# A change to a kernel

A Trainium2 kernel in Tile. Each change is traced through the code before it is run; then its result is given, and at the end why.

## The inputs

From the reference program:

~~~python
D_MODEL = 1024
BATCH = 1
SEQ = 512
DEPTH = 2
MEM_LEN = 256
HEAD_DIM = 64
N_SB_HEADS = 8
N_FOX_HEADS = 8
N_MEM_HEADS = 4
MEM_HEAD_DIM = 128
SB_W = N_SB_HEADS * HEAD_DIM
FOX_W = N_FOX_HEADS * HEAD_DIM
MEM_W = N_MEM_HEADS * MEM_HEAD_DIM
N_BRANCH = 3
IN_W = 3 * SB_W + 3 * FOX_W + N_FOX_HEADS + MEM_W
D_FF = ((8 * D_MODEL // 3 + 127) // 128) * 128
Q_BLOCK = 128
RMS_EPS = 1e-6
kernel_name = 'hybrid_sb_fox_mem_macaron'
_drawn_inputs = setup_inputs
def setup_inputs(seed: int = 0) -> dict:
    key = jax.random.key(seed)
    ks = jax.random.split(key, 32)
    L = DEPTH
    def w(k, shape, fan_in):
        return jax.random.normal(k, shape, jnp.float32) * (fan_in ** -0.5)
    def gain(k, shape):
        return 1.0 + 0.05 * jax.random.normal(k, shape, jnp.float32)
    return {
        'x': jax.random.normal(ks[0], (BATCH, SEQ, D_MODEL), jnp.float32),
        'mem': jax.random.normal(ks[1], (BATCH, MEM_LEN, D_MODEL), jnp.float32),
        'ffn1_pre_g': gain(ks[2], (L, D_MODEL)),
        'ffn1_post_g': gain(ks[3], (L, D_MODEL)),
        'ffn1_w_gate': w(ks[4], (L, D_MODEL, D_FF), D_MODEL),
        'ffn1_w_up': w(ks[5], (L, D_MODEL, D_FF), D_MODEL),
        'ffn1_w_down': w(ks[6], (L, D_FF, D_MODEL), D_FF),
        'mix_pre_g': gain(ks[7], (L, D_MODEL)),
        'mix_post_g': gain(ks[8], (L, D_MODEL)),
        'w_in': w(ks[9], (L, D_MODEL, IN_W), D_MODEL),
        'b_forget': 2.0 + 0.5 * jax.random.normal(ks[10], (L, N_FOX_HEADS), jnp.float32),
        'mem_norm_g': gain(ks[11], (D_MODEL,)),
        'w_mem_kv': w(ks[12], (L, D_MODEL, 2 * MEM_W), D_MODEL),
        'w_gate': w(ks[13], (L, D_MODEL, N_BRANCH * D_MODEL), D_MODEL),
        'b_gate': 0.02 * jax.random.normal(ks[14], (L, N_BRANCH * D_MODEL), jnp.float32),
        'w_br_sb': w(ks[15], (L, SB_W, D_MODEL), SB_W),
        'w_br_fox': w(ks[16], (L, FOX_W, D_MODEL), FOX_W),
        'w_br_mem': w(ks[17], (L, MEM_W, D_MODEL), MEM_W),
        'w_out': w(ks[18], (L, D_MODEL, D_MODEL), D_MODEL),
        'ffn2_pre_g': gain(ks[19], (L, D_MODEL)),
        'ffn2_post_g': gain(ks[20], (L, D_MODEL)),
        'ffn2_w_gate': w(ks[21], (L, D_MODEL, D_FF), D_MODEL),
        'ffn2_w_up': w(ks[22], (L, D_MODEL, D_FF), D_MODEL),
        'ffn2_w_down': w(ks[23], (L, D_FF, D_MODEL), D_FF),
    }
def setup_inputs(seed=0):
    import zlib
    import numpy as np
    out = dict(_drawn_inputs(seed))
    spreads = {}
    factors = {'mem_norm_g': 5.854, 'b_gate': 7.169}
    for name, (base, spread) in spreads.items():
        noise = np.random.default_rng([zlib.crc32(name.encode()), seed]).standard_normal(out[name].shape)
        drawn = base * np.exp(spread * noise) if base else spread * noise
        out[name] = __import__('jax').numpy.asarray(drawn.astype(out[name].dtype))
    for name, factor in factors.items():
        out[name] = (out[name] * factor).astype(out[name].dtype)
    return out
~~~

## The kernel

This version passes the check below. Parts that the changes do not touch are left out, as marked.

~~~python
import itertools
from contextlib import ExitStack, contextmanager
import concourse.bass as bass
import concourse.tile as tile
from concourse import mybir
from concourse.masks import make_identity
from concourse._compat import with_exitstack
F32 = mybir.dt.float32
F32R = mybir.dt.float32r
BF16 = mybir.dt.bfloat16
AF = mybir.ActivationFunctionType
ALU = mybir.AluOpType
AX = mybir.AxisListType
PSUM = bass.MemoryType.PSUM
P = 128
# ... lines 16 to 45 left out
):
    nc = tc.nc
    _, S, D = x.shape
    M = mem.shape[1]
    L = w_in.shape[0]
    NT = S // P
    ND = D // P
    MT = M // P
# ... lines 54 to 58 left out
    NF = 22
    FC = 8
    NC = 2
# ... lines 62 to 65 left out
    sb = ctx.enter_context(tc.tile_pool(name="sb", bufs=1))
# ... lines 67 to 79 left out
        return sb.tile([P, S], F32, tag="f32t", bufs=5, name=name)
    BUFS = {"u": 2, "v": 6, "q": 2, "k": 2, "o": 8, "tri": 2, "raw": 2, "rs": 1, "cs": 1, "wh": 4, "wl": 4, "f": 4}
    def stile(shape, tag, name, dt=F32R):
        return sb.tile(shape, dt, tag=tag, bufs=BUFS[tag], name=name)
    def blk(tag, name):
        return stile([P, 2, S], tag, name)
    def pbank(tag, name):
        return ps.tile([P, S], F32, tag=tag, bufs=4, name=name)
# ... lines 88 to 91 left out
    def vectors():
# ... lines 93 to 127 left out
        at = next(k for k in reversed(range(len(traced))) if traced[k] is mark or traced[k].name == mark.name) + 1
# ... lines 129 to 136 left out
    HALVES = (slice(0, S // 2), slice(S // 2, S))
    FULL = slice(0, S)
    def split(h_ap, l_ap, src, scale=None, later=False):
        if scale is None:
            both = [nc.scalar.copy(h_ap, src)]
            make = lambda: nc.vector.tensor_tensor(l_ap, src, h_ap.bitcast(F32), ALU.subtract)
        else:
            both = [nc.scalar.activation(h_ap, src, AF.Copy, scale=scale)]
            make = lambda: nc.vector.scalar_tensor_tensor(l_ap, src, scale, h_ap.bitcast(F32), ALU.mult, ALU.subtract)
        if later:
            return make
        both.append(make())
        if Q.pinned:
            for ins in both:
                tc.keep_in_program_order(ins)
# ... lines 152 to 155 left out
    def sigmoid_neg(t, z, bias):
        log1p_exp(t, z, bias=bias)
        nc.vector.scalar_tensor_tensor(t, z, bias, t, ALU.add, ALU.max)
        nc.scalar.activation(t, t, AF.Exp, scale=-1.0)
    def mm3(pt, lh, ll, rh, rl, start, stop, free=False):
        nc.tensor.matmul(pt, lh, rh, start=start, stop=False, skip_group_check=free)
        nc.tensor.matmul(pt, lh, rl, start=False, stop=False, skip_group_check=free)
        nc.tensor.matmul(pt, ll, rh, start=False, stop=stop, skip_group_check=free)
    def gemm(pt, units, m, act, ks=None):
        last = sum(un.nk for un in units) - 1
        for un in units:
            for k in range(un.nk):
                kk = un.k0 + k
                if ks is not None and kk not in ks:
                    continue
                c = slice(m * P, (m + 1) * P)
                ah, al = act(kk)
                mm3(pt, un.h[:, k, c], un.l[:, k, c], ah, al, kk == 0, kk == last)
                yield 3 * pt.shape[1] * PE_US
    def quad_act(ts):
        return lambda k, c=FULL: (ts[k // 4][:, k % 4, 0, c], ts[k // 4][:, k % 4, 1, c])
    def list_act(ts):
        return lambda k, c=FULL: (ts[k][:, 0, c], ts[k][:, 1, c])
    PE_US = 1 / 2370.0
    class Unit:
        def __init__(self, src, k0, nk, c0, ncol, name, scale=None):
            self.tags, self.place = ("wh", "wl"), "raw"
            self.src, self.k0, self.nk, self.c0, self.ncol, self.name, self.scale = src, k0, nk, c0, ncol, name, scale
# ... lines 184 to 195 stand in the diff
        def load(self):
            if self.h is not None:
                return
            self.fetch()
            self.split_from(self.raw[:])
# ... lines 201 to 208 stand in the diff
            if isinstance(self.tags, str):
                both = stile([P, 2] + shape[1:], self.tags, "w_" + self.name)
                self.h, self.l = both[:, 0], both[:, 1]
            else:
                self.h = stile(shape, self.tags[0], "wh_" + self.name)[:]
# ... lines 214 to 227 stand in the diff
                                     .rearrange("(k p) c -> p k c", p=P))
        def fetch(self):
            if self.fetched:
# ... lines 231 to 270 stand in the diff
        def get(self, *key):
            if key not in self.got:
                self.got[key] = self.make(*key)
# ... lines 274 to 285 stand in the diff
            self.jobs.append((units, run, ready))
            return len(self.jobs)
        def step(self, limit):
            while True:
                if self.gen is None:
                    if self.at >= limit:
                        return None
                    units, run, ready = self.jobs[self.at]
                    if ready is not None and not ready():
# ... lines 295 to 299 left out
                    self.gen = run()
                for us_ in self.gen:
                    self.since += us_
                    return us_
                self.gen = None
                self.at += 1
                self.since = 0.0
        def load_ahead(self, n=AHEAD):
            ahead, i = 0, self.at + 1
            while i < len(self.jobs) and ahead < n:
                for un in self.jobs[i][0]:
# ... lines 311 to 314 left out
        def load_next(self, n):
            for units, _, _ in self.jobs[self.at + 1:]:
                for un in units:
                    if un.h is None:
                        if n == 0:
                            return
                        un.load()
                        n -= 1
        def fetch_ahead(self):
# ... lines 324 to 332 stand in the diff
        def past(self, n, us_, limit):
            self.until(n)
            while self.at == n and self.since < us_ and self.step(limit) is not None:
                pass
        def spawn(self, chain):
            self.chains.append([self.t, chain])
        def weave(self, chain, limit, must=0):
            self.chains, self.t = [], 0.0
            if chain is not None:
                self.spawn(chain)
            while self.chains or self.at < must:
                c = min(self.chains, key=lambda c: c[0]) if self.chains else None
                if c is not None and c[0] <= self.t:
                    kind, us_ = next(c[1], (None, 0.0))
                    if kind is None:
                        self.chains.remove(c)
                    elif kind == "pe":
                        self.t += us_
                    else:
                        c[0] = self.t + us_
                    continue
                dt = self.step(limit)
                if dt is not None:
                    self.t += dt
                else:
                    assert self.chains or self.at >= must
                    self.t = max([self.t] + [min(c[0] for c in self.chains)] if self.chains else [self.t])
    Q = Queue()
    hT = []
    hsave = nc.dram_tensor("hsave", (NT, P, D), F32, kind="Internal").ap()
    HF = (slice(0, S), slice(S, D))
    FULL_D = slice(0, D)
    def new_h(name):
        hT[:] = [stile([P, D], "o", f"h{name}_{t}", F32) for t in range(NT)]
    assert D == 32 * 32
    RS = -16.0
    def rstd(st, a, b=None):
        s, m, y, w = st[:, a:a + 1], st[:, 3:4], st[:, 4:5], st[:, 5:6]
        if b is None:
            nc.scalar.activation(y, s, AF.Ln, bias=eps_t[:])
            nc.vector.tensor_scalar(m, s, D * EPS, None, ALU.add)
        else:
            nc.vector.tensor_scalar(m, s, st[:, b:b + 1], D * EPS, ALU.add, ALU.add)
            nc.scalar.activation(y, m, AF.Ln)
        nc.scalar.activation(y, y, AF.Exp, scale=-0.5)
# ... lines 378 to 380 left out
    class Sub:
        def __init__(self, name, g_post, g_pre, half, tag, slack=0.0):
            self.slack = slack
            self.name, self.g_post, self.g_pre, self.half, self.tag = name, g_post, g_pre, half, tag
            self.done, self.us = set(), []
        def ready(self, tiles):
            return lambda: self.done.issuperset(tiles)
        def begin(self):
            self.fs = [stile([P, D], "f", f"f{self.name}_{t}", F32) for t in range(NT)]
        def gains(self, quick=False):
            if quick:
                ones, rows = tmp("ones")[0:1, 0:P], [tmp(f"grow{hf}")[0:1] for hf in range(2)]
# ... lines 393 to 404 left out
            self.sf, self.sh = ([sb.tile([P, 6], F32, tag="ns" + x, bufs=NT, name=f"n{x}{self.name}_{t}")
                                 for t in range(NT)] for x in "fh")
        def squared(self, src, st, a, junk):
            nc.scalar.activation(junk, src, AF.Square, accum_out=st[:, a:a + 1])
        def scaled(self, dst, src, hf):
            c = RS * (0.5 if self.half else 1.0)
            nc.vector.scalar_tensor_tensor(dst, src, c, self.gp[:, HF[hf]], ALU.mult, ALU.mult)
        def alloc(self):
            if not self.us:
                self.us = [stile([P, 4, 2, S], "u", f"us_{self.name}_{i}") for i in range(2)]
# ... lines 415 to 418 left out
        def residual(self, t):
            r = rstd(self.sf[t], 0, 1)
            f, h = self.fs[t], hT[t]
            if self.g_pre is None:
                for c in HF:
                    nc.vector.scalar_tensor_tensor(h[:, c], f[:, c], r, h[:, c], ALU.mult, ALU.add)
                    nc.sync.dma_start(out[0, t * P:(t + 1) * P, c], h[:, c])
            else:
                nc.vector.scalar_tensor_tensor(h[:], f[:], r, h[:], ALU.mult, ALU.add)
                self.squared(h[:], self.sh[t], 0, f[:])
        def normed(self, t, parts=(FULL_D,)):
            r = rstd(self.sh[t], 0)
            for c in parts:
                nc.vector.scalar_tensor_tensor(self.fs[t][:, c], hT[t][:, c], r, self.gq[:, c], ALU.mult, ALU.mult)
        def turned(self, t):
            self.alloc()
            ts_ = slice(t * P, (t + 1) * P)
            for hf in range(2):
                pt = pbank("z", f"ut{self.name}_{t}_{hf}")
# ... lines 438 to 440 left out
                split(self.us[hf][:, :, 0, ts_], self.us[hf][:, :, 1, ts_],
                      pt[:].rearrange("p (e q) -> p e q", e=4), scale=RS)
            self.done.add(t)
        def chain(self, t):
            self.residual(t)
            if self.g_pre is not None:
                yield ("wait", W_H)
                self.normed(t)
                yield ("wait", W_U[t] + self.slack)
# ... lines 450 to 471 stand in the diff
        def halved(f, ug, uu, half):
            if half == 0:
                st["p"] = [pbank("mm", f"p{x}{name}_{f + m}") for x in "gu" for m in range(2)]
            else:
                Q.hold, Q.pinned = False, True
                Q.load_ahead()
                Q.pinned = False
            c = HALVES[half]
            for uns, pts in ((ug, st["p"][:2]), (uu, st["p"][2:])):
                for low in (False, True):
                    for un in uns:
                        for k, (m, pt) in itertools.product(range(un.nk), enumerate(pts)):
                            kk, cols = un.k0 + k, slice(m * P, (m + 1) * P)
                            wh, wl = un.h[:, k, cols], un.l[:, k, cols]
                            ah, al = act(kk, c)
                            if low:
                                nc.tensor.matmul(pt[:, c], wh, al, start=False, stop=False, skip_group_check=True)
                                nc.tensor.matmul(pt[:, c], wl, ah, start=False, stop=kk == ND - 1, skip_group_check=True)
                            else:
                                nc.tensor.matmul(pt[:, c], wh, ah, start=kk == 0, stop=False, skip_group_check=True)
                            yield (1 + low) * S // 2 * PE_US
# ... lines 493 to 507 stand in the diff
                nc.vector.tensor_tensor(f, f, pt, ALU.add)
                return f
            s = tmp(f"f{name}_{t}")
            nc.vector.tensor_tensor(s[:], f, pt, ALU.add)
            return s[:]
        def first_factor(ci, n):
            a = lambda i, j: hr[2 * ci + j][:, :, HALVES[i]]
            nm = f"{name}_{ci}_{n}"
            h, l = (stile([P, FC // 2, S // 2], "v", f"a{x}{nm}")[:] for x in "hl")
            if n == 2:
                st["s", ci] = stile([P, FC // 2, S // 2], "v", f"as{nm}", F32)[:]
            s = st.get(("s", ci))
            if n == 2:
                nc.vector.tensor_tensor(s, a(1, 0), a(1, 1), ALU.add)
            elif n == 3:
                nc.vector.tensor_tensor(s, s, a(0, 0), ALU.subtract)
            elif n == 4:
                nc.vector.tensor_tensor(s, a(0, 1), s, ALU.subtract)
# ... lines 526 to 535 stand in the diff
            if n < 6:
                first_factor(ci, n + 1)
            if n in (0, 1, 2):
                st["b", SUM[n]] = [pbank("z", f"pd{name}_{ci}_{n}_{e}") for e in range(2)]
            pts = st["b", SUM[n]]
            h, l = st["a", ci, n]
            opens, ends = n in (0, 1, 2), n in (1, 4, 6)
            for un in uns:
                for k in range(un.nk):
                    kk = un.k0 + k
                    for e in range(2):
                        c = slice(e * P, (e + 1) * P)
                        mm3(pts[e][:], h[:, kk, c], l[:, kk, c], un.h[:, k], un.l[:, k], opens and kk == 0,
                            ends and kk == FC // 2 - 1, free=True)
                        yield 3 * S * PE_US
            i, hf = TO[n]
            for e in range(2):
                f = dst.fs[2 * i + e][:, HF[hf]]
                if ci == 0 and n in (0, 2, 3, 6):
                    nc.scalar.copy(f, pts[e][:])
# ... lines 556 to 603 stand in the diff
        def tiles(uns, hf, ts, done=None):
            pts = [pbank("mm", f"p{name}_{hf}_{t}") for t in ts]
            for un in uns:
                for k in range(un.nk):
                    kk = un.k0 + k
                    for t, pt in zip(ts, pts):
                        ah, al = act(kk, slice(t * P, (t + 1) * P))
                        mm3(pt[:], ah, al, un.h[:, k], un.l[:, k], kk == 0, kk == ktiles - 1)
                        yield 3 * S * PE_US
                if done is not None:
                    done()
            last = len(ts) == 1
            for t, src in [(t, emit(t, hf, pt[:], last)) for t, pt in zip(ts, pts)]:
                dst.result(t, hf, src)
        def late(uns, hf, t):
            Q.hold = True
            ends = t == NT - 1 and not marks["next"][0]
            yield from tiles(uns, hf, (t,), (lambda: Q.load_next(1)) if ends else None)
            Q.spawn(dst.chain(t))
            if ends:
                Q.hold = False
        uns = [[Unit(w, k, 2, hf * S, S, f"{name}_{i}_{k}") for k in range(0, ktiles, 2)] for i, hf in enumerate((0, 1, 0))]
        def first():
            for un in uns[1] + marks["next"][0]:
                un.load()
            if before is not None:
                before()
            dst.gains()
            yield from tiles(uns[0], 0, PAIRS[0])
        def second():
            again = iter(uns[2])
            yield from tiles(uns[1], 1, PAIRS[1], lambda: next(again).load())
        Q.add(uns[0], first)
        marks["next"] = [], []
        marks["late"] = Q.add([], lambda: iter(()))
        for t in PAIRS[0]:
            Q.add(uns[1] if t == 0 else [], lambda t=t: late(uns[1], 1, t))
        Q.add(marks["next"][0], second)
        for t in PAIRS[1]:
            marks["end"] = Q.add(uns[2] if t == 2 else marks["next"][1], lambda t=t: late(uns[2], 0, t))
    mem_rstd = cst.tile([P, MT, 2], F32, name="mem_rstd")
    def mem_norm(l, mn):
        mn[:] = [stile([P, ND, M], "tri", f"mn{l}_{i}") for i in range(2)]
        raws = []
        for t in range(MT):
            raw = stile([P, D], "v", f"mraw{l}_{t}", F32)
            nc.sync.dma_start(raw[:], mem[0, t * P:(t + 1) * P, :])
            if l == 0:
                ss = mem_rstd[:, t]
                nc.scalar.activation(mn[t][:, 0:D // M], raw[:].rearrange("p (a b) -> p a b", b=M), AF.Square,
                                     accum_out=ss[:, 0:1])
                nc.vector.tensor_scalar(ss[:, 0:1], ss[:, 0:1], 1.0 / D, EPS, ALU.mult, ALU.add)
                nc.scalar.activation(ss[:, 1:2], ss[:, 0:1], AF.Ln)
                nc.scalar.activation(ss[:, 1:2], ss[:, 1:2], AF.Exp, scale=-0.5)
                nc.vector.tensor_scalar(ss[:, 0:1], ss[:, 0:1], ss[:, 1:2], None, ALU.mult)
                nc.vector.tensor_scalar(ss[:, 0:1], ss[:, 0:1], ss[:, 1:2], None, ALU.mult)
                nc.vector.tensor_scalar(ss[:, 0:1], ss[:, 0:1], -0.5, 1.5, ALU.mult, ALU.add)
                nc.vector.tensor_scalar(ss[:, 1:2], ss[:, 1:2], ss[:, 0:1], None, ALU.mult)
            nc.vector.tensor_scalar(raw[:], raw[:], mem_rstd[:, t, 1:2], None, ALU.mult)
            raws.append(raw)
        yield 0.0
        for i in range(ND // 2):
            pt = pbank("z", f"mt{l}_{i}")
            for j in range(2):
                for t in range(MT):
                    nc.tensor.transpose(pt[:, j * M + t * P:j * M + (t + 1) * P],
                                        raws[t][:, (2 * i + j) * P:(2 * i + j + 1) * P], ident[:])
            for j in range(2):
                d = 2 * i + j
                src = pt[:, j * M:(j + 1) * M]
                nc.scalar.activation(mn[0][:, d], src, AF.Copy, scale=memg[:, d:d + 1])
                nc.vector.scalar_tensor_tensor(mn[1][:, d], src, memg[:, d:d + 1],
                                               mn[0][:, d].bitcast(F32), ALU.mult, ALU.subtract)
            yield 0.45
    def mem_kv(l, mn, ks, vs):
# ... lines 679 to 686 left out
        def values(c, un):
            vt = stile([P, 2, MT, 256], "v", f"mv{l}_{c}")
            pt = yield from vproj(un, mact, range(MT), f"pmv{l}_{c}")
            split(vt[:, 0].rearrange("p t c -> p (t c)"), vt[:, 1].rearrange("p t c -> p (t c)"), pt[:])
            vs.append(vt)
# ... lines 692 to 694 left out
        un = [wpair(w_mem_kv[l], ND, 512 + c * 256, f"mv{l}_{c}") for c in range(2)]
        Q.add(un[0], lambda: values(0, un[0]))
        return lambda: Q.add(un[1], lambda: values(1, un[1]))
    def vproj(units, act, tiles, name):
        pt = pbank("mm", name)
        for i, t in enumerate(tiles):
            o = pt[:, i * 256:(i + 1) * 256]
            ts_ = slice(t * P, (t + 1) * P)
            for un in units:
                for k in range(un.nk):
                    ah, al = act(un.k0 + k)
                    first = i == 0 and un.k0 + k == 0
# ... lines 707 to 712 left out
        t = stile([P, 1 + 2 * TRIW // P, P], "tri", name)
        nc.gpsimd.memset(t[:, 0].bitcast(F32), 0.0)
        return t
    def tri_part(t, part, kt, lo=0):
# ... lines 717 to 721 left out
        r, rl, _ = HEAD_ROWS[j]
# ... lines 723 to 732 left out
    def transposed(ptile, name):
        tri = tri_tile("pt" + name)
# ... lines 735 to 740 left out
    def stick_head(q, k, vts, pj, j, ot, name):
# ... lines 742 to 746 left out
        for i in reversed(range(NT)):
# ... lines 748 to 759 left out
            back = t[:, w - 1::-1]
# ... lines 761 to 772 left out
        r, ro, _ = HEAD_ROWS[j]
# ... lines 774 to 780 left out
    def fox_head(q, k, vts, pj, j, qk, ot, name, ahead):
# ... lines 782 to 794 left out
            st = sb.tile([P, 2], F32, tag="st", bufs=8, name=f"st{name}_{i}")
# ... lines 796 to 803 left out
        tri = transposed(ptile, name)
# ... lines 805 to 809 left out
    def mem_head(q, ks, vs, hd, ot, name, begun):
        scale = P ** -0.5
        pts = []
        for i2 in range(NT // 2):
            pz = pbank("z", f"z{name}_{i2}")
            for e in range(2):
                i = 2 * i2 + e
                qs = slice(i * P, (i + 1) * P)
                kk = ks[hd // 2]
# ... lines 819 to 836 left out
        tri = stile([P, 2, MT * S], "tri", "pt" + name)
# ... lines 838 to 869 left out
        cs = stile([P, S], "cs", f"cs{l}")
# ... lines 871 to 875 left out
    def mixing(l, src, ks, vs, rest, dst):
        act = lambda k, c=FULL: quad_act(src.us)(k, c)
        st, marks = {}, {}
# ... lines 879 to 886 left out
        def v_gates(br, c, un):
            st["fl"] = sb.tile([P, NT, NH], F32, tag="fl", bufs=1, name=f"fl{l}")
            for t in range(NT):
# ... lines 890 to 893 left out
                for un1 in un:
                    for k in range(un1.nk):
                        kk = un1.k0 + k
# ... lines 897 to 909 left out
        def proj(key, un, scale):
            nm = f"{key[0]}{l}_{key[1]}_{key[2]}"
# ... lines 912 to 943 left out
        def merge(br, w_br, dp, apart=False):
            ug = wpair(w_gate[l], ND, br * D + dp * 256, f"wg{l}_{br}_{dp}", scale=-1.0)
            ub = wpair(w_br[l], NP, dp * 256, f"wb{l}_{br}_{dp}")
            gate = {}
            def sigmoid(m):
                d = 2 * dp + m
                nm = f"{l}_{br}_{d}"
                pg = pbank("mm", "pg" + nm)
# ... lines 952 to 954 left out
            def run():
# ... lines 956 to 958 left out
                for m in range(2):
                    d = 2 * dp + m
                    nm = f"{l}_{br}_{d}"
# ... lines 962 to 989 left out
        marks[heads[0]] = len(Q.jobs)
        for i, (br, _) in enumerate(heads):
# ... lines 992 to 1008 left out
        down(w_out[l], ND, lambda k, c=FULL: list_act(st["ms"])(k, c), lambda t, hf, pt, last: pt, f"wo{l}", dst, marks, reload)
        def run():
# ... lines 1011 to 1014 left out
            def mems():
# ... lines 1016 to 1019 left out
                def part(g):
                    for kind, us_ in g:
                        yield (kind, us_)
                        if kind == "wait":
                            return
                gen = head(0)
                yield from part(gen)
                for i in range(NMH):
# ... lines 1028 to 1030 left out
                    for kind, us_ in gen:
                        if kind == "wait" and i + 1 == NMH:
# ... lines 1033 to 1036 left out
                    gen = following
# ... lines 1038 to 1067 left out
    subs = [Sub("x", None, (0, 0), False, "k")]
# ... lines 1069 to 1073 left out
        for _ in range(n):
            tc.keep_in_program_order(nc.tensor.matmul(wps[:], wsb[:, 0:P], wsb[:, 0:S], start=True, stop=True))
    def begin():
        sub = subs[0]
        new_h("x")
        Q.hold = True
# ... lines 1080 to 1083 left out
        ug = Q.jobs[0][0]
        for un in ug[2:]:
            un.place = "v"
        for un in ug[:2]:
            un.fetch()
        nc.sync.dma_start(hT[2][:], x[0, 2 * P:3 * P, :])
        for un in ug[2:]:
# ... lines 1091 to 1095 left out
        def turn(t, hf):
# ... lines 1097 to 1101 left out
            lows[t, hf] = split(sub.us[hf][:, :, 0, ts_], sub.us[hf][:, :, 1, ts_],
                                pt[:].rearrange("p (e q) -> p e q", e=4), scale=RS, later=True)
        def stats(t):
            sub.squared(hT[t][:], sub.sh[t], 0, sub.fs[t][:])
            return rstd(sub.sh[t], 0)
        def scaled(t, hf, r):
            nc.vector.scalar_tensor_tensor(sub.fs[t][:, HF[hf]], hT[t][:, HF[hf]], r, sub.spread[hf][:], ALU.mult, ALU.mult)
        with in_order(nc.scalar, nc.vector):
# ... lines 1110 to 1116 left out
            low0 = ug[0].split_from(ug[0].raw[:], later=True)
# ... lines 1118 to 1121 left out
            low1 = ug[1].split_from(ug[1].raw[:], later=True)
# ... lines 1123 to 1125 left out
            ug[0].loaded()
# ... lines 1127 to 1129 left out
            ug[1].loaded()
# ... lines 1131 to 1133 left out
            for un in ug[2:]:
                un.load()
            for pt, c in zip(sub.spread, HF):
                nc.scalar.copy(sub.gq[:, c], pt[:])
            sub.squared(hT[3][:], sub.sh[3], 0, sub.fs[3][:])
            sub.normed(3)
        sub.done.update((0, 1))
        for t, us_ in ((2, 6.5), (3, 3.2)):
# ... lines 1142 to 1147 stand in the diff
    wps, wsb = pbank("z", "warm"), tmp("warm").bitcast(BF16)
    nc.vector.memset(wsb[:, 0:S], 0.0)
    mc = None
# ... lines 1151 to 1157 stand in the diff
            Q.weave(begin(), ma["first"])
            more_constants()
        else:
            for part, units in zip(mc["next"], (ma["early"][:2], ma["early"][2:])):
                part.extend(units)
# ... lines 1163 to 1169 stand in the diff
    boundary(mc, mc["end"], mc["end"])
_INS = ['x', 'mem', 'ffn1_pre_g', 'ffn1_post_g', 'ffn1_w_gate', 'ffn1_w_up', 'ffn1_w_down',
        'mix_pre_g', 'mix_post_g', 'w_in', 'b_forget', 'mem_norm_g', 'w_mem_kv', 'w_gate', 'b_gate',
        'w_br_sb', 'w_br_fox', 'w_br_mem', 'w_out',
        'ffn2_pre_g', 'ffn2_post_g', 'ffn2_w_gate', 'ffn2_w_up', 'ffn2_w_down']
def kernel(**inputs):
    import numpy as _np
    import concourse.bacc as _bacc
# ... lines 1178 to 1180 left out
    for name in _INS:
        a = _np.ascontiguousarray(inputs[name])
        arrays[f"in_{name}_dram"] = a
        args.append(nc.dram_tensor(f"in_{name}_dram", a.shape, mybir.dt.from_np(a.dtype), kind="ExternalInput").ap())
    args.append(nc.dram_tensor("out_0_dram", (1, 512, 1024), F32, kind="ExternalOutput").ap())
# ... lines 1186 to 1189 left out
~~~

## The check

Each version is built for the chip and then run in the instruction-level simulator with its race detector on. The run must end, and the outputs must be finite and agree with the reference within bounds. A version can fail by a data race, a semaphore race, a deadlock, NaN or inf, wrong values, a read of memory that it has not written, or a refusal by the build. The simulator fills memory that was never written with NaN and refuses most reads of bytes that still belong to an earlier tile. Tile gives a tile its slot at its first write; tiles of one tag take their slots in the order in which the code first writes them, while other ready work may be reordered; a deadlock over slots is found when the kernel is built. The race detector takes semaphore waits and drains, with what follows from them, as order. Queue order serves between TensorE's matmuls and transposes, except in the row-tile case below; on another engine it does not order a compute instruction's write after an earlier compute instruction's read, whatever the distance. It also counts as data races, when nothing orders them, two engines on one PSUM bank and 32-partition quadrant, reads included; two matmuls from different row tiles of one tiling mode into one bank and quadrant; and two Pool instructions in which different Q7 cores both read or both write the same 16 partitions, the cores being counted from each operand's start partition. A wait on an engine's compute instruction covers its earlier compute instructions. Most reads of SBUF or PSUM bytes last written under another tensor's name are refused, padding included.

## Change 1, to the kernel above

~~~diff
--- before.py
+++ after.py
@@ -184,12 +184,10 @@
             self.h = self.raw = None
         def waits(self):
             return self.raw is None and self.h is None
-        def ring(self):
-            return self.place == "raw"
         def fetch(self):
             if not self.waits():
                 return
-            Q.fetched += self.ring()
+            Q.took(self.place, 1)
             self.raw = stile([P, self.nk, self.ncol], self.place, "raw_" + self.name, F32)
             nc.sync.dma_start(self.raw[:], self.src[self.k0 * P:(self.k0 + self.nk) * P, self.c0:self.c0 + self.ncol]
                               .rearrange("(k p) c -> p k c", p=P))
@@ -201,8 +199,7 @@
             self.loaded()
         def loaded(self):
             self.raw = None
-            if self.ring():
-                Q.fetched -= 1
+            Q.took(self.place, -1)
             Q.fetch_ahead()
         def split_from(self, raw, **how):
             shape = [P, self.nk, self.ncol]
@@ -214,14 +211,12 @@
                 self.l = stile(shape, self.tags[1], "wl_" + self.name)[:]
             return split(self.h, self.l, raw, scale=self.scale, **how)
     class BlockUnit(Unit):
-        BLOCKS = ((0, 0), (1, 0), (0, 0), None, None, (0, 1), (1, 0))
-        def __init__(self, n, src, rows, k0, nk, ncol, keep, name):
+        BLOCKS = ((0, 0), (1, 0), (0, 0), (1, 1), (1, 1), (0, 0), (1, 0))
+        def __init__(self, n, src, rows, k0, nk, ncol, keep, name, place="raw"):
             super().__init__(src, k0, nk, 0, ncol, name)
-            self.n, self.rows, self.keep, self.fetched = n, rows, keep, False
+            self.n, self.rows, self.keep, self.fetched, self.place = n, rows, keep, False, place
         def waits(self):
             return not self.fetched
-        def ring(self):
-            return self.BLOCKS[self.n] is not None
         def block(self, dst, b):
             r = (b[0] * self.rows + self.k0) * P
             return nc.sync.dma_start(dst, self.src[r:r + self.nk * P, b[1] * self.ncol:(b[1] + 1) * self.ncol]
@@ -231,40 +226,22 @@
                 return
             self.fetched = True
             if self.n == 2:
-                tc.keep_in_program_order(self.block(self.keep.get(0, self.k0), (0, 1)))
-            if self.n == 3:
-                tc.keep_in_program_order(self.block(self.keep.get(1, self.k0), (1, 1)))
-            if self.ring():
-                Q.fetched += 1
-                self.raw = stile([P, self.nk, self.ncol], "raw", "raw_" + self.name, F32)
-                self.block(self.raw[:], self.BLOCKS[self.n])
+                tc.keep_in_program_order(self.block(self.keep.get(self.k0), (0, 1)))
+            Q.took(self.place, 1)
+            self.raw = stile([P, self.nk, self.ncol], self.place, "raw_" + self.name, F32)
+            self.block(self.raw[:], self.BLOCKS[self.n])
         def load(self):
             if self.h is not None:
                 return
             self.fetch()
-            t = self.keep.get(0, self.k0) if self.n >= 2 else None
-            b = self.keep.get(1, self.k0) if self.n >= 3 else None
-            if self.n < 2:
-                src = self.raw[:]
-            elif self.n == 2:
-                nc.vector.tensor_tensor(t, t, self.raw[:], ALU.subtract)
-                src = t
-            elif self.n == 3:
-                nc.vector.tensor_tensor(t, b, t, ALU.subtract)
-                src = t
-            elif self.n == 4:
-                src = b
-            elif self.n == 5:
-                nc.vector.tensor_tensor(b, b, self.raw[:], ALU.subtract)
-                src = b
-            else:
-                nc.vector.tensor_tensor(t, t, self.raw[:], ALU.subtract)
-                src = t
+            src = raw = self.raw[:]
+            if self.n in (2, 3, 5, 6):
+                t = self.keep.get(self.k0)
+                src = raw if self.n == 5 else t
+                a, b = (t, raw) if self.n in (2, 5) else (raw, t)
+                nc.vector.tensor_tensor(src, a, b, ALU.subtract)
             self.split_from(src)
-            if self.ring():
-                self.raw = None
-                Q.fetched -= 1
-            Q.fetch_ahead()
+            self.loaded()
     class Keep:
         def __init__(self, make):
             self.make, self.got = make, {}
@@ -274,12 +251,13 @@
             return self.got[key]
     def wpair(src, ktiles, c0, name, scale=None):
         return [Unit(src, k, min(4, ktiles - k), c0, 256, f"{name}_{k}", scale) for k in range(0, ktiles, 4)]
+    RINGS = {"raw": BUFS["raw"], "o": 2}
     class Queue:
         AHEAD = 4
         def __init__(self):
             self.jobs, self.at, self.gen, self.hold = [], 0, None, False
             self.chains, self.t = [], 0.0
-            self.fetched = 0
+            self.fetched = {place: 0 for place in RINGS}
             self.pinned = False
             self.since = 0.0
         def add(self, units, run, ready=None):
@@ -324,9 +302,12 @@
             for units, _, _ in self.jobs[self.at:]:
                 for un in units:
                     if un.waits():
-                        if un.ring() and self.fetched == BUFS["raw"]:
+                        if un.place in RINGS and self.fetched[un.place] == RINGS[un.place]:
                             return
                         un.fetch()
+        def took(self, place, n):
+            if place in RINGS:
+                self.fetched[place] += n
         def until(self, n):
             while self.at < n and self.step(n) is not None:
                 pass
@@ -450,22 +431,29 @@
                 self.turned(t)
                 yield ("pe", 0.9)
     W_H, W_U = 4.8, (8.0, 7.0, 6.5, 6.5)
-    def ffn(l, src, wg, wu, wd, dst, name, spare, aside=None):
+    NG = 2
+    ORDER = (0, 2, 1, 3, 4, 5, 6)
+    SUM = (0, 1, 2, 0, 2, 0, 0)
+    TO = ((0, 0), (0, 0), (1, 1), (0, 1), (0, 1), (1, 1), (1, 0))
+    park = [nc.dram_tensor(f"park{i}", (NT, P, D), F32, kind="Internal").ap() for i in range(2 * L)]
+    def ffn(l, src, wg, wu, wd, dst, name, spare, parked, plan, aside=None):
         hid, st = {}, {}
         hr = {}
+        f0 = NC * FC
         tags = ["q"] * 2 + ["o"] * 4
         act = lambda k, c=FULL: quad_act(src.us)(k, c)
+        def hidden_rows(i):
+            if i not in hr:
+                hr[i] = stile([P, FC // 2, S], ("k", "tri")[2 * i // FC], f"hr{name}_{i}", F32)
+            return hr[i]
         def hidden(f, pg, pu):
             s = tmp(f"s{name}_{f}")
             nc.scalar.activation(s[:], pg[:], AF.Silu)
-            if f < NC * FC:
-                i = 2 * f // FC
-                if f % (FC // 2) == 0:
-                    hr[i] = stile([P, FC // 2, S], ("k", "tri")[f // FC], f"hr{name}_{i}", F32)
-                nc.vector.tensor_tensor(hr[i][:, f % (FC // 2)], pu[:], s[:], ALU.mult)
+            if f < f0:
+                nc.vector.tensor_tensor(hidden_rows(2 * f // FC)[:, f % (FC // 2)], pu[:], s[:], ALU.mult)
                 return
             nc.vector.tensor_tensor(s[:], pu[:], s[:], ALU.mult)
-            hid[f] = blk(tags[f - NC * FC], f"hid{name}_{f}")
+            hid[f] = blk(tags[f - f0], f"hid{name}_{f}")
             split(hid[f][:, 0], hid[f][:, 1], s[:])
             if f == NF - 1:
                 tc.keep_in_program_order(nc.scalar.preload_act_table_set("natural_log_exp_and_others"))
@@ -493,15 +481,123 @@
             if half == 1:
                 for m in range(2):
                     hidden(f + m, st["p"][m], st["p"][2 + m])
-        def gates(f, ug):
-            st[f] = [pbank("mm", f"pg{name}_{f + m}") for m in range(2)]
-            for m in range(2):
+                leave()
+        def leave():
+            if parked is not None:
+                for t in range(NT):
+                    nc.sync.dma_start(parked[t], hT[t][:])
+        def back():
+            new_h(f"f{name}")
+            for t in range(NT):
+                if parked is not None:
+                    nc.sync.dma_start(hT[t][:], parked[t])
+                else:
+                    nc.sync.dma_start(hT[t][:], x[0, t * P:(t + 1) * P, :])
+        def gates(f, ug, ms=range(2)):
+            if ms[0] == 0:
+                st[f] = [pbank("mm", f"pg{name}_{f + m}") for m in range(2)]
+            for m in ms:
                 yield from gemm(st[f][m][:], ug, m, act)
-        def ups(f, uu):
-            for m in range(2):
+        def ups(f, uu, ms=range(2)):
+            for m in ms:
                 pu = pbank("mm", f"pu{name}_{f + m}")
                 yield from gemm(pu[:], uu, m, act)
                 hidden(f + m, st[f][m], pu)
+        def block(i, j, part):
+            return src.us[j][:, :, part, HALVES[i]]
+        def sums():
+            whole = lambda nm: stile([P, 4, S // 2], "f", nm + name, F32)[:]
+            tt = nc.vector.tensor_tensor
+            def fp32(i, j):
+                t = whole(f"x{i}{j}")
+                tt(t, block(i, j, 0).bitcast(F32), block(i, j, 1).bitcast(F32), ALU.add)
+                return t
+            def pair(n, t):
+                h, l = (stile([P, 4, S // 2], "o" if n == 4 else "v", f"u{x}{name}_{n}")[:] for x in "hl")
+                split(h, l, t)
+                st["u", n] = h, l
+            x21 = fp32(1, 0)
+            s = fp32(1, 1)
+            yield
+            tt(s, x21, s, ALU.add)
+            pair(2, s)
+            yield
+            x11 = fp32(0, 0)
+            tt(s, s, x11, ALU.subtract)
+            pair(3, s)
+            yield
+            tt(x11, x11, x21, ALU.subtract)
+            tt(s, block(0, 1, 0).bitcast(F32), s, ALU.subtract)
+            tt(s, s, block(0, 1, 1).bitcast(F32), ALU.add)
+            yield
+            pair(4, s)
+            yield
+            pair(5, x11)
+        def beside(gen, steps, every):
+            for i, us_ in enumerate(gen):
+                if i % every == 0:
+                    next(steps, None)
+                yield us_
+            for _ in steps:
+                pass
+        def in_product(n):
+            if n in (0, 1, 6):
+                i, j = ((0, 0), (0, 1), None, None, None, None, (1, 1))[n]
+                return [block(i, j, part) for part in range(2)]
+            return st["u", n]
+        def feature_product(ci, up, n, uns):
+            nm = f"{name}{'gu'[up]}_{ci}_{n}"
+            if n in (0, 1, 2):
+                st["c", n] = [pbank("z" if n == 0 else "mm", f"pw{nm}_{e}") for e in range(2)]
+            if n == 1:
+                for e in range(2):
+                    nc.scalar.copy(st["c", 1][e][:], st["c", 0][e][:])
+            if n == 0:
+                if not up:
+                    st["s", ci] = {}
+            pts = st["c", SUM[n]]
+            h, l = in_product(n)
+            opens, ends = n in (0, 2), n in (1, 4, 6)
+            for un in uns:
+                for k in range(un.nk):
+                    kk = un.k0 + k
+                    for f in range(FC // 2):
+                        c = slice(f * P, (f + 1) * P)
+                        o = pts[f // 2][:, (f % 2) * S // 2:(f % 2 + 1) * S // 2]
+                        mm3(o, un.h[:, k, c], un.l[:, k, c], h[:, kk], l[:, kk], opens and kk == 0 and f % 2 == 0,
+                            ends and kk == FC // 2 - 1, free=True)
+                        yield 3 * (S // 2) * PE_US
+            if n == 0:
+                return
+            q = TO[n]
+            g = st["s", ci]
+            if not up and q not in g:
+                g[q] = stile([P, FC // 2, S // 2], "f", f"s{name}_{ci}_{q[0]}{q[1]}", F32)[:]
+            g = g[q]
+            r = hidden_rows(2 * ci + q[1])[:, :, HALVES[q[0]]] if up else g
+            for e in range(2):
+                p = pts[e][:].rearrange("p (f q) -> p f q", f=2)
+                re, ge = r[:, 2 * e:2 * e + 2], g[:, 2 * e:2 * e + 2]
+                if n in (2, 3):
+                    nc.scalar.copy(re, p)
+                elif n in (4, 5):
+                    nc.vector.tensor_tensor(re, re, p, ALU.add)
+                elif up:
+                    nc.vector.tensor_tensor(re, p, ge, ALU.mult)
+                else:
+                    nc.scalar.activation(re, p, AF.Silu)
+            if n in (4, 5):
+                if up:
+                    nc.vector.tensor_tensor(r, r, g, ALU.mult)
+                else:
+                    nc.scalar.activation(r, r, AF.Silu)
+        def feature_products(ci, up):
+            w, nm = (wu if up else wg)[l, :, ci * FC * P:(ci + 1) * FC * P], f"{'gu'[up]}{name}_{ci}"
+            keep = Keep(lambda k0: stile([P, 2, S], "o", f"t{nm}_{k0}", F32)[:])
+            for n in ORDER:
+                uns = [BlockUnit(n, w, ND // 2, k, 2, S, keep, f"{nm}_{n}_{k}", ("raw", "o")[k // 2])
+                       for k in range(0, ND // 2, 2)]
+                yield uns, (lambda n=n, uns=uns: feature_product(ci, up, n, uns))
         def down_out(t, hf, pt, last):
             f = dst.fs[t][:, HF[hf]]
             if not last:
@@ -526,10 +622,8 @@
             elif n == 5:
                 nc.vector.tensor_tensor(s, a(0, 0), a(1, 0), ALU.subtract)
             src = (a(0, 0), a(0, 1), s, s, s, s, a(1, 1))[n]
-            split(h, l, src, scale=-1.0 if n == 6 else None)
+            split(h, l, src)
             st["a", ci, n] = h, l
-        SUM = (0, 1, 2, 0, 2, 0, 0)
-        TO = ((0, 0), (0, 0), (1, 1), (0, 1), (0, 1), (1, 1), (1, 0))
         def product(ci, n, uns):
             if n == 0 and ci == 0:
                 dst.begin()
@@ -556,48 +650,54 @@
                 else:
                     nc.vector.tensor_tensor(f, f, pts[e][:], ALU.add)
         def products(ci):
-            def make(i, k0):
-                if ci == 0:
-                    return stile([P, 2, S], "qo"[i], f"bt{name}_{i}_{k0}", F32)[:]
-                if k0 == 0:
-                    st["bt", i] = stile([P, 2, 2, S], "k", f"bt{name}_{i}", F32)
-                return st["bt", i][:, k0 // 2]
-            keep, w = Keep(make), wd[l, ci * FC * P:(ci + 1) * FC * P]
+            keep = Keep(lambda k0: stile([P, 2, S], "o", f"bt{name}_{ci}_{k0}", F32)[:])
+            w = wd[l, ci * FC * P:(ci + 1) * FC * P]
             for n in range(7):
                 uns = [BlockUnit(n, w, FC // 2, k, 2, S, keep, f"d{name}_{ci}_{n}_{k}") for k in range(0, FC // 2, 2)]
                 yield uns, (lambda n=n, uns=uns: product(ci, n, uns))
-        marks, todo = {}, iter(())
-        for f in range(0, NF, 2):
+        marks, made = {}, {}
+        def plain(f):
             ug = wpair(wg[l], ND, f * P, f"g{name}_{f}")
             uu = wpair(wu[l], ND, f * P, f"u{name}_{f}")
-            if f == 0:
-                marks["early"] = ug + uu
-                for un, place in zip(ug + uu, ("tri", "tri", (spare, spare), (spare, spare))):
-                    un.tags = place
-                Q.add(ug + uu, lambda ug=ug, uu=uu: halved(0, ug, uu, 0), src.ready((0, 1)))
-                Q.add([], lambda ug=ug, uu=uu: halved(0, ug, uu, 1), src.ready(range(NT)))
-                marks["first"] = len(Q.jobs)
-                continue
-            ci = f // FC if f % FC == FC - 2 and f < NC * FC else None
-            Q.add(ug, lambda f=f, ug=ug: gates(f, ug))
-            for one in todo:
-                Q.add(*one)
-                break
-            if ci is not None:
-                Q.add([], lambda ci=ci: iter(first_factor(ci, 0) or ()))
-            Q.add(uu, lambda f=f, uu=uu: ups(f, uu))
-            if ci is not None:
-                todo = products(ci)
-            for one in todo:
-                Q.add(*one)
-                break
-            if f == FC - 2 and name == "a0":
-                Q.add([], vectors)
+            return ug, uu
+        def first_pair():
+            ug, uu = plain(f0)
+            marks["early"] = ug + uu
+            for un, place in zip(ug + uu, ("tri", "tri", (spare, spare), (spare, spare))):
+                un.tags = place
+            Q.add(ug + uu, lambda: halved(f0, ug, uu, 0), src.ready((0, 1)))
+            Q.add([], lambda: halved(f0, ug, uu, 1), src.ready(range(NT)))
+            marks["first"] = len(Q.jobs)
+        def queue(what):
+            kind, n = what[0], what[1]
+            if kind in "gu":
+                if n not in made:
+                    made[n] = plain(n)
+                ms = (what[2],) if what[-1] in (0, 1) and len(what) == 3 else range(2)
+                uns = made[n][kind == "u"]
+                run = (lambda: gates(n, uns, ms)) if kind == "g" else (lambda: ups(n, uns, ms))
+                if what[-1] == "sums":
+                    run = (lambda: beside((gates if kind == "g" else ups)(n, uns), sums(), 3))
+                Q.add(uns if ms[0] == 0 else [], run)
+            elif kind == "a":
+                Q.add([], lambda: iter(first_factor(n, 0) or ()))
+            else:
+                if what not in made:
+                    made[what] = products(n) if kind == "d" else feature_products(n, kind == "U")
+                for one in made[what]:
+                    Q.add(*one)
+                    break
+        first_pair()
+        for what in plan:
+            queue(what)
+        for what in made.values():
+            assert isinstance(what, tuple) or not list(what)
+        if name == "a0":
+            Q.add([], vectors)
         if aside is not None:
             Q.add([], aside)
-        f0 = NC * FC
         hact = lambda k, c=FULL: (hid[f0 + k][:, 0, c], hid[f0 + k][:, 1, c])
-        down(wd[l, f0 * P:], NF - f0, hact, down_out, f"d{name}", dst, marks)
+        down(wd[l, f0 * P:], NF - f0, hact, down_out, f"d{name}", dst, marks, back)
         return marks
     def down(w, ktiles, act, emit, name, dst, marks, before=None):
         PAIRS = ((0, 1), (2, 3))
@@ -1142,6 +1242,9 @@
             yield ("wait", us_)
             sub.turned(t)
             yield ("pe", 0.9)
+    PLAN = [("g", 18), ("u", 18, "sums")] + 7 * [("G", 0)] + 7 * [("U", 0)] + 7 * [("G", 1)] + 6 * [("U", 1)] \
+        + [("a", 0), ("U", 1), ("d", 0), ("d", 0), ("g", 20, 0), ("d", 0), ("d", 0), ("g", 20, 1), ("d", 0), ("d", 0),
+           ("u", 20, 0), ("a", 1), ("d", 0), ("d", 1), ("d", 1), ("u", 20, 1)] + 6 * [("d", 1)]
     def boundary(before, must, limit):
         Q.until(before["late"])
         Q.weave(None, limit, must)
@@ -1151,7 +1254,7 @@
     for l in LAYERS:
         i, mn = 3 * l, []
         ma = ffn(l, subs[i], ffn1_w_gate, ffn1_w_up, ffn1_w_down, subs[i + 1], f"a{l}", "v",
-                 lambda l=l, mn=mn: mem_norm(l, mn))
+                 park[2 * l] if l else None, PLAN, lambda l=l, mn=mn: mem_norm(l, mn))
         rest = mem_kv(l, mn, *kvs[l])
         mb = mixing(l, subs[i + 1], *kvs[l], rest, subs[i + 2])
         if l == 0:
@@ -1163,7 +1266,7 @@
             boundary(mc, mc["end"], ma["first"])
         boundary(ma, ma["end"], mb["first"])
         mb["run"]()
-        mc = ffn(l, subs[i + 2], ffn2_w_gate, ffn2_w_up, ffn2_w_down, subs[i + 3], f"c{l}", "o")
+        mc = ffn(l, subs[i + 2], ffn2_w_gate, ffn2_w_up, ffn2_w_down, subs[i + 3], f"c{l}", "o", park[2 * l + 1], PLAN)
         for part, units in zip(mb["next"], (mc["early"][:2], mc["early"][2:])):
                 part.extend(units)
         boundary(mb, mb["end"], mc["first"])
~~~

### Trace

1. The diff in order.
   - `Unit.ring` is gone. `Q.took(place, ±1)` counts raw tiles per ring ("raw": 2, "o": 2).
   - `BlockUnit`: new `BLOCKS`, one kept tile `t` per `k0`, a `place` argument, and new subtractions in `load`.
   - `Queue.fetched` becomes a dict.
   - `ffn`: `ORDER`, `SUM`, `TO`, DRAM `park`, `leave`/`back`, `hidden_rows` (tags "k"/"tri"), `sums` (tags "f", "v", "o"), `feature_product` (PSUM tags "z", "mm"; SBUF "f"), `feature_products`, `queue` and `plan`.
   - `first_factor`: the scale of -1 is dropped. `products`: all kept tiles go to tag "o".
   - `PLAN` is added, and both `ffn` calls pass a park tensor and the plan.

2. Weight factors. n=2: `t` = B01, then `t - raw` = B01-B00. n=3: `raw - t` = B11-B01+B00. n=4: raw B11. n=5: `t - raw` with raw B00 gives B11-B01, written into raw. n=6: `raw - t` = B10-B11+B01-B00. The old n=6 had the opposite sign and was paired with `scale=-1.0` on the activation. Both minus signs go together, so the algebra closes.

3. Activation factors in `sums`. s = x10+x11 (n=2), s-x00 (n=3), x01-s (n=4), x00-x10 (n=5). They match `first_factor`. The sums C00=P0+P1, C01=P0+P3+P2+P4, C11=P0+P3+P5+P2 and C10=P0+P3+P5+P6 fit `SUM` and `TO`. With `ORDER`, n=2 comes before n=1, and `n in (2, 3)` copies first while `(4, 5)` add afterwards. This closes.

4. PSUM seed for n=1. `nc.scalar.copy(st["c", 1][e][:], st["c", 0][e][:])` is followed by matmuls without start, as `opens = n in (0, 2)`. The Trainium skill's PSUM page says that ScalarE writes do not set the bits, so an add happens only where an earlier matmul left the bit set. `halved` is a danger: its second half starts again with `start=kk == 0` and clears the bits of columns 0 to 255. After it, however, `("g", 18)` and `("u", 18)` take four "mm" tiles and write all 512 columns of each. If those take the four different slots, every bit is set before n=1. The slot choice among free banks is not printed, so this remains a possible fault, not a certain one.

5. "f" slots (4). `sums` uses three: x21, s, x11. G(0) then writes four, in the order (1,1), (0,0), (0,1), (1,0). G(1) reuses each after the multiply in U(0). `dst.begin` takes four more after U(1) has read its four. This is consistent provided that U(1) can finish.

6. "hr" tiles: `stile([P, FC // 2, S], ("k", "tri")[2 * i // FC], ...)`. The old code indexed with `f // FC`, at f = 0, 4, 8, 12 for i = 0, 1, 2, 3, giving 0, 0, 1, 1. Does the new index agree? With `FC = 8`: i=0 gives 0//8=0; i=1 gives 2//8=0; i=2 gives 4//8=0; i=3 gives 6//8=0. It does not agree. All four tiles take tag "k", and "tri" is never chosen. `BUFS` has `"k": 2`.

7. Lifetimes of those tiles. U(0) has ci=0. At n=2, q=(1,1), `hidden_rows(1)` is first written and takes one "k" slot. At n=1, q=(0,0), `hidden_rows(0)` takes the other. Both slots are full. U(0) at n=3, 4, 5, 6 only fills or adds to halves of these two tiles.

8. U(1), ci=1. Its second job is n=2, q=(1,1), so `hidden_rows(2*1+1)` = hr[3] is first written by `nc.scalar.copy(re, p)`. It needs a "k" slot, so hr[0] or hr[1] must be released, which means that every accessor of one of them has run. The readers are `first_factor(0, n)` through `a = lambda i, j: hr[2 * ci + j]...`. hr[0] is last read at n=5 (`a(0, 0)`, `a(1, 0)`), and hr[1] at n=6 (`a(1, 1)`). In `PLAN`, `("a", 0)` stands after six of the seven U(1) jobs, and the n=5 factor is traced only inside the d(0) product with n=4.

9. Could the scheduler save this by running those readers earlier? `first_factor(0, 0)` and a few more need only "v" tiles (6 slots), two per n and a third at n=2. n=0 and n=1 take four and n=2 needs three, so the later ones wait until d(0) matmuls release earlier pairs. n=5 therefore cannot run without d(0) products.

10. Can those d(0) products run? n=0 opens two "z" banks and n=1 opens two more. U(1) holds two of the four "z" banks in `st["c", 0]` until its n=6 result is read, and that read writes hr[2], which has no slot. n=3 of U(1) also evacuates its "z" banks into hr[3]. d(0) n=1 therefore lacks its "z" banks.

11. A second side of the same cycle: d(0) n=0 ends with `nc.scalar.copy(f, pts[e][:])` into `dst.fs`, four "f" tiles. The four "f" slots are held by G(1)'s `st["s", 1]` tiles. Their releases wait for U(1)'s multiplies, `tt(r, r, g)` or `(re, p, ge)`, which write hr[2] and hr[3]. Those wait for the "k" slots, which wait for `first_factor(0, 5)` or later, and that waits for d(0). The cycle is closed by slots alone, so no reordering breaks it.

12. Could hr[2] or hr[3] be avoided? `hidden` no longer reaches the rows: the plain pairs are f=16, 18 and 20, all at least `f0` = 16. Only `feature_product` with `up` calls `hidden_rows`, and U(1) is in `PLAN` seven times. Every ffn meets the cycle, the first one already.

13. Remaining places. Parking: `leave` writes `parked[t]` after both halves and `back` reads the same tensor; layer 0 re-reads `x`. The `new_h` tiles are written by DMA before use. "o" demand is high (two raw, two kept, a `pair(4)`, hid tiles), but its waits come after the finding. PSUM operands for VectorE: `tt(re, p, ge)` has one PSUM input, which is legal.

14. Ranking. The bit seed of step 4 is possible only and would show at run time. The slot cycle of steps 6 to 11 holds on every schedule and is met while the kernel is scheduled, before anything runs. The forecast is a deadlock over the "k" slots found at build: `2 * i // FC` yields 0 for i=2 and 3, where the lifetimes need "tri".

Verdict before the run: it deadlocks (chance of passing: 3 in 100).

### Result

The version deadlocked.

~~~text
DeadlockException: Deadlock detected!
Tile cs1_17508 (needed by I-17509, InstMemset from kernel.py::971) is waiting for a slot of tag 'cs' of pool 'sb' (bufs=1); all of that tag's slots are held by cs0_5868.
Tile hra0_3_2159 (needed by I-2160, InstTensorCopy from kernel.py::582) is waiting for a slot of tag 'k' of pool 'sb' (bufs=2); all of that tag's slots are held by hra0_0_1312, hra0_1_1245.
Tile wh_ua0_1_6_0_2292 (needed by I-2294, InstTensorCopy from kernel.py::141) is waiting for a slot of tag 'wh' of pool 'sb' (bufs=4); all of that tag's slots are held by wh_ua0_1_4_0_2162, wh_ua0_1_4_2_2168, wh_ua0_1_5_0_2230, wh_ua0_1_5_2_2237.
Tile raw_da0_0_1_0_2358 (needed by I-2359, InstDMACopy from kernel.py::222) is waiting for a slot of tag 'raw' of pool 'sb' (bufs=2); all of that tag's slots are held by raw_da0_0_0_0_2234, raw_da0_0_0_2_2296.
Tile asa0_0_2_2551 (needed by I-2552, InstTensorTensor from kernel.py::617) is waiting for a slot of tag 'v' of pool 'sb' (bufs=6); all of that tag's slots are held by aha0_0_0_2417, aha0_0_1_2503, ala0_0_0_2418, ala0_0_1_2504, uha0_5_651, ula0_5_652.
If the tiles on a line above must be live at the same time, raise bufs= for their tag or give some of them another tag.
  line 1289, in kernel: with tile.TileContext(nc) as tc:
~~~

## Trying a fix

Steps 6 to 11 found this fault. The message confirms them: `hra0_3_2159` waits for tag 'k' (bufs=2), held by `hra0_0_1312` and `hra0_1_1245`. Only indexing the tag by `i // 2` puts rows 2 and 3 on "tri", already sized for two.

~~~diff
--- before.py
+++ after.py
@@ -445,5 +445,5 @@
         def hidden_rows(i):
             if i not in hr:
-                hr[i] = stile([P, FC // 2, S], ("k", "tri")[2 * i // FC], f"hr{name}_{i}", F32)
+                hr[i] = stile([P, FC // 2, S], ("k", "tri")[i // 2], f"hr{name}_{i}", F32)
             return hr[i]
         def hidden(f, pg, pu):
~~~

Rows 0 and 1 fill "k"; rows 2 and 3 take the two "tri" slots, free once `halved` has used its early weights, and are last read before `mem_norm` needs them. U(1) can then finish and free its "f", "z" and "v" tiles. At most eight "o" tiles appear live: two raw, two kept, `pair(4)` and hid. The open risk is step 4: seeded "mm" banks may have clear bits in columns 0 to 255, giving wrong values. Chance of passing: 84 in 100.

The patched version passed the check.

The run confirms the deadlock's cause and that the written bits suited the schedule built; it does not prove step 4 for another slot choice, and the patched version was not run on a chip. The patch cures the fault and gives up nothing of the change. The try's "Only indexing the tag by `i // 2`" is false: `4 * i // FC` gives the same tags. Speed was not timed.

## Why change 1 failed

Tiles of one tag share its `bufs` slots, and when all are held, a new tile waits until every access of one of the held tiles has run; this is Tile's slot rule. Before the change the index was `f // FC` over feature indices, which gave 0, 0, 1, 1 for the four rows and so put two under each tag.

On a chip. The build stops while the instructions are being ordered, so no program exists and nothing reaches a chip.

The trace in hindsight. The forecast before the run was right. Step 6 decided it, and steps 7 and 8 found the held rows and the blocked writer.

Step 1, "both `ffn` calls pass a park tensor", is false: at l=0 the first call passes `None`. Step 13, "layer 0 re-reads `x`", holds only for that first call; the second uses `park[1]`.

Step 9 counts six "v" slots for the factors but leaves out the pair of `pair(5, x11)`. Four slots remain, so the factors stop at the first write of n=2, as the message shows; the step's conclusion stands.

The "z" and "f" cycles of steps 10 and 11 are not in the message. Step 4's seed lines stand unchanged in the patched version. Its pass shows that they gave right values in the schedule built, not that they would under any slot choice.

To carry over. When a tag index is rewritten from one loop variable to another, evaluate it for every index value, then compare the tiles live under each tag with its `bufs`, following the last use of each held tile.
